# A change to a kernel

A Trainium2 kernel in raw Bass. Each change is traced through the code before it is run; then its result is given, and at the end why.

## The inputs

From the reference program:

~~~python
D_MODEL = 1024
BATCH = 1
SEQ = 256
DEPTH = 2
HEAD_DIM = 64
N_DIFF_HEADS = 4
DIFF_V_DIM = 2 * HEAD_DIM
DIFF_QK = N_DIFF_HEADS * 2 * HEAD_DIM
DIFF_WIDTH = N_DIFF_HEADS * DIFF_V_DIM
N_FOX_HEADS = 8
FOX_WIDTH = N_FOX_HEADS * HEAD_DIM
N_BUCKETS = 32
MAX_DISTANCE = 128
Q_BLOCK = 128
N_KEYS = 128
N_EXPERTS = N_KEYS * N_KEYS
PEER_HEADS = 8
PEER_TOPK = 16
PEER_QDIM = 256
PEER_HALF = PEER_QDIM // 2
TOKEN_BLOCK = 128
EPS = 1e-6
IN_SIZES = (DIFF_QK, DIFF_QK, DIFF_WIDTH, FOX_WIDTH, FOX_WIDTH, FOX_WIDTH, N_FOX_HEADS, D_MODEL, D_MODEL)
IN_WIDTH = sum(IN_SIZES)
N_META = 16
BLOCK = 128
MLA_HEADS = 4
Q_LORA = 256
KV_LORA = 256
QK_NOPE = 128
QK_ROPE = 64
QK_HEAD = QK_NOPE + QK_ROPE
V_HEAD = 128
MLA_WIDTH = MLA_HEADS * V_HEAD
RET_HEADS = 4
RET_HEAD = 128
RET_WIDTH = RET_HEADS * RET_HEAD
MIX_WIDTH = MLA_WIDTH + RET_WIDTH
IN_SIZES_2 = (Q_LORA, KV_LORA, QK_ROPE, RET_WIDTH, RET_WIDTH, RET_WIDTH, RET_WIDTH)
N_IN = sum(IN_SIZES_2)
ROPE_BASE = 10000.0
def setup_inputs(seed=0):
    out = dict(first_inputs(seed))
    for name, value in second_inputs(seed + 1).items():
        if name != "x":
            out[name + "_2"] = value
    return out
def setup_inputs(seed=0):
    import zlib
    import numpy as np
    out = dict(_drawn_inputs(seed))
    spreads = {}
    factors = {'norm2_g': 4.837,
     'q_a_norm_g_2': 6.656,
     'kv_a_norm_g_2': 2.85,
     'q_norm_g_2': 6.089,
     'k_norm_g_2': 6.881,
     'mla_out_norm_g_2': 3.222,
     'ret_norm_g_2': 5.749,
     'ret_norm_b_2': 5.63,
     'ffn_norm_g_2': 3.385}
    for name, (base, spread) in spreads.items():
        noise = np.random.default_rng([zlib.crc32(name.encode()), seed]).standard_normal(out[name].shape)
        drawn = base * np.exp(spread * noise) if base else spread * noise
        out[name] = __import__('jax').numpy.asarray(drawn.astype(out[name].dtype))
    for name, factor in factors.items():
        out[name] = (out[name] * factor).astype(out[name].dtype)
    return out
~~~

## The kernel

This version passes the check below. Parts that the changes do not touch are left out, as marked.

~~~python
import math
from contextlib import ExitStack
import numpy as np
import concourse.bass as bass
from concourse import mybir
ALU = mybir.AluOpType
ACT = mybir.ActivationFunctionType
AX = mybir.AxisListType
F32 = mybir.dt.float32
U32 = mybir.dt.uint32
P = 128
D = 1024
KC = D // P
# ... lines 14 to 25 left out
PH = 8
TOPK = 16
NEXP = 128 * 128
SLOTS = PH * TOPK
RANKS = [(0, 1, 16), (1, 1, 8), (2, 1, 5), (3, 1, 4), (4, 1, 3), (5, 3, 2), (8, 8, 1)]
CAND = sum(n * m for _, n, m in RANKS)
# ... lines 32 to 40 left out
GB = 4
UB = 2 * GB
PAIRS = PH // 2
PART = 2 * TOPK
GROUPS = PART // GB
BANKS = 4
C1_N1, C1_N2, C1_SUB, C1_LAM, C1_BF, C1_LI, C1_FF, C1_KEY = 0, 8, 16, 17, 273, 274, 276, 340
NC1 = 596
C2_N1, C2_N2, C2_QA, C2_KVA, C2_QG, C2_KG, C2_MO, C2_RG, C2_RB, C2_KPE = 0, 8, 16, 18, 20, 22, 24, 28, 32, 36
NC2 = C2_KPE + KC * 64
K_ID, K_FLIP, K_CEN, K_PM, K_PR, K_MASK, K_IOTA, K_OH = 0, 128, 256, 384, 512, 576, 960, 1010
NK1 = K_OH + 384
K2_D, K2_CR, K2_SR, K2_CM, K2_SM, K2_MASK = 0, 1088, 1360, 1632, 1904, 2176
NK2 = K2_MASK + T2
GROUPS_A = (["st1", "bc1", "dq", "dk", "dv", "fq", "fk", "ff", "fv"] + [f"gate{t}" for t in range(4)]
            + ["fo0", "dst", "fo1", "dbc", "do0", "do1", "out0", "out1", "st2", "bc2", "hn0", "hn1"]
            + ["wq0", "s0", "wq1", "wq2", "s1", "wq3", "s2", "s3"])
NG = len(GROUPS_A)
GA = {n: i for i, n in enumerate(GROUPS_A)}
FREED = {"bc1": ("a_h", KC), "bc2": ("a_h", 2 * KC), "dbc": ("a_y", 1), "fo0": ("a_fo", 1), "fo1": ("a_fo", 2),
         "do0": ("a_do", 1), "do1": ("a_do", 2), "out0": ("a_x", 1), "out1": ("a_x", 2)}
EVACS = [n for n in GROUPS_A if n not in FREED]
FREED.update({n: ("a_evac", i + 1) for i, n in enumerate(EVACS)})
PER_TILE = {"a_pj": NG, "a_evac": len(EVACS), "a_sq": 5, "a_s": MAPS, "a_t": DH + FH, "a_o": DH + FH, "a_e": MAPS,
            "a_pt": DH + FH, "a_or": DH + FH, "a_misc": 2, "a_h": 2 * KC, "a_sr": MAPS, "a_p": MAPS, "a_y": 3,
            "a_fo": 2, "a_do": 2, "a_x": 2, "a_c": 1, "a_z": 1, "a_r": 3}
LAST_GROUP = (["dq", "dk", "dv", "fq", "fk", "fv"] + [f"gate{t}" for t in range(4)] + ["fo1", "do1", "out0", "out1"]
# ... lines 68 to 73 stand in the diff
UNIT = {2 * h + 1: h for h in range(DH)} | {2 * DH + h: DH + h for h in range(FH)}
T0 = META + P
LATE = 4
def groups2(t, l):
    return ((["fst", "fbc"] if l == 0 else []) + ["st1", "bc1", "cqA", "cqB", "kpe", "qnA", "qnB", "sa", "qrA", "qrB", "knA", "knB", "v"]
            + (["vm"] if t == 0 else []) + ["rqA", "rqB", "sqk", "rkA", "kbA", "kbB", "kfA", "kfB", "rkB", "rv"]
            + (["rvm"] if t == 0 else []) + ["sm", "rgA", "mbA", "mbB", "sr", "rgB", "rbA", "rbB"]
            + [f"out{c}" for c in "ABCD"] + ["st2", "bc2"] + [f"{x}{j}" for j in range(FC // 2) for x in "gu"]
            + [f"dn{c}" for c in range(KC)])
def squares2(l):
    return ((["f0", "f1"] if l == 0 else []) + [f"n{i}" for i in range(4)] + ["cqA", "cqB", "kpe", "qnA", "qnB", "qrA", "qrB", "knA", "knB"]
            + ["mo", "ro"] + [f"m{i}" for i in range(4)])
def roots2(l):
    return (["f"] if l == 0 else []) + ["n1", "kv", "q", "k", "m", "r", "n2"]
UNITS2 = [(t, l) for t in range(2) for l in range(DEPTH)]
FREED2 = {"fbc": ("b_f", KC), "bc1": ("b_h", KC), "bc2": ("b_h", 2 * KC), "rqA": ("b_rot", 1), "rqB": ("b_rot", 2),
          "rkA": ("b_rot", 3), "rkB": ("b_rot", 4), "kbA": ("b_kr", 1), "kbB": ("b_kr", 2), "kfA": ("b_kn", 1), "kfB": ("b_kn", 2),
          "rv": ("b_rv", 1), "rvm": ("b_rv", 2), "rgA": ("b_rg", 1), "rgB": ("b_rg", 2), "mbA": ("b_y", 2), "mbB": ("b_y", 4),
          "rbA": ("b_ty", 2), "rbB": ("b_ty", 4)}
FREED2.update({f"out{c}": ("b_x", i + 1) for i, c in enumerate("ABCD")})
FREED2.update({f"dn{c}": ("b_x", c + 5) for c in range(KC)})
FREED2.update({f"g{j}": ("b_g", j + 1) for j in range(FC // 2)})
FREED2.update({f"u{j}": ("b_act", j + 1) for j in range(FC // 2)})
EVACS2 = {(t, l): [n for n in groups2(t, l) if n not in FREED2] for t, l in UNITS2}
S_USES = {0: ["meta", "m0", "m1", "m2", "r0", "m3", "r1", "r2", "r3"], 1: ["m0", "m1", "m2", "r0", "m3", "r1", "r2", "r3"]}
O_USES = ["m0", "m1", "r0", "m2", "r1", "m3", "r2", "r3"]
TURNS2 = {0: ["meta", "m0", "m1", "m2", "m3"], 1: ["m0", "m1", "m2", "m3"]}
# ... lines 101 to 110 left out
BASE = {n: [sum(per_unit(n, t, l) for t, l in UNITS2[:v]) for v in range(len(UNITS2) + 1)] for n in PER_UNIT}
Q0 = [UNITS * NG + sum(len(groups2(t, l)) for t, l in UNITS2[:v]) for v in range(len(UNITS2) + 1)]
# ... lines 113 to 119 left out
def spread_over(cost, slots):
    total, at, out = sum(cost), 0.0, []
# ... lines 122 to 125 left out
SLOT2 = spread_over(COST2 * 2, PAIRS * GROUPS)
def program(nc, x_in, meta_in, ws, c1_in, c2_in, fin_g, rel, k1_in, k2_in, eu, ev, out):
    with ExitStack() as ctx:
        def sem(name):
            return ctx.enter_context(nc.semaphore(name))
# ... lines 131 to 133 left out
            def sb(name, shape, dt=F32):
                return stack.enter_context(nc.sbuf_tensor(name, shape, dt))
            return sb
        def part(buf, at, *shape):
            n = math.prod(shape)
            v = buf[:, at:at + n]
            names = "abc"[:len(shape)]
            if len(shape) == 1:
                return v
            return v.rearrange(f"p ({' '.join(names)}) -> p {' '.join(names)}",
                               **{k: s for k, s in zip(names, shape)})
# ... lines 145 to 148 left out
            def sb(n, shape, dt=F32):
                used[name] += math.prod(shape[1:])
                return base(n, shape, dt)
            return sb
        sb = tensors(ctx)
# ... lines 154 to 159 left out
        ident = kst[:, K_ID:K_ID + P]
        flip = kst[:, K_FLIP:K_FLIP + P]
        mask = kst[:, K_MASK:K_MASK + 384]
        iota = kst[:, K_IOTA:K_IOTA + CAND]
        zeros = eps[:, 2:3].to_broadcast([P, 512])
# ... lines 165 to 190 left out
        sb = region(ctx, "second")
# ... lines 192 to 202 left out
        with ExitStack() as ffn:
            sf = tensors(ffn)
            actT = sf("actT", [P, FC, T0])
            gt = sf("gt", [P, 2, 2, T0])
        cq = sb("cq", [P, 4, T0])
        sqo = cq
        kpg, kro, sqp = sb("kpg", [64, T0]), sb("kro", [64, T0]), sb("sqp", [64, T0])
        rq = sb("rq", [P, RH, T0])
        qn, qr = sb("qn", [P, MH, T0]), sb("qr", [64, MH, T0])
        yT = sb("yT", [P, KC, T0])
        sqc, sqq, sqk, sqm = rq, yT[:, 0:4, :], yT[:, 4:8, :], qn
        soft0 = sb("soft0", [P, 6 * T0])
        nl0, ex0, pr0 = (part(soft0, 2 * T0 * i, 2, T0) for i in range(3))
        rot = soft0[:, 0:4 * T0].rearrange("p (h t) -> p h t", h=4)
        sil = soft0[:, 0:4 * T0].rearrange("p (h t) -> p h t", h=4)
        turned0 = sb("turned0", [P, 4 * P + 2 * T0 + 2 * P])
        pt0, rp0 = part(turned0, 0, 2, 2 * P), part(turned0, 4 * P, 2, T0 + P)
        sqr = part(turned0, 0, 4, T0)
        msoft = sb("msoft", [META, 3, MH * META])
        mcol = sb("mcol", [META, 4, MH])
        if used["first"] > used["second"]:
            sb("spare", [P, used["first"] - used["second"]])
        cosR, sinR = (k2st[:, c:c + T2] for c in (K2_CR, K2_SR))
        cosM, sinM = (k2st[0:64, c:c + T2] for c in (K2_CM, K2_SM))
        mask2 = k2st[:, K2_MASK:K2_MASK + T2]
        with ExitStack() as gather_stage:
# ... lines 229 to 239 stand in the diff
            bestv, bestf, bestp = sb("bestv", [P, 2, TOPK]), sb("bestf", [P, 2, TOPK]), sb("bestp", [P, 2, TOPK], U32)
            gexp, gates, gsum = sb("gexp", [P, 2, TOPK]), sb("gates", [P, PART]), sb("gsum", [P, 2, 2])
            idxf = sb("idxf", [P, PART])
            idx = sb("idx", [P, 2, PART], U32)
            dots, gl, wgt = (sb(n, [P, 2, GB]) for n in ("dots", "gl", "wgt"))
            onehot = urow[0:BUCKETS, 0, 0:384]
            gvec = urow[0:DH, 1, 0:384]
            toeplitz = urow[:, 2, :].rearrange("p (h n) -> p h n", h=DH)
        with ExitStack() as late:
            sb = tensors(late)
            wlate = sb("wlate", [P, LATE, TILE])
            kn1, kr1 = sb("kn1", [P, MH, P]), sb("kr1", [64, MH, P])
            rk1 = sb("rk1", [P, RH, P])
            v1, rv1 = sb("v1", [P, 512]), sb("rv1", [P, 512])
            nl1, ex1, pr1 = (sb(n, [P, 2, T2]) for n in ("nl1", "ex1", "pr1"))
            pt1, rp1 = sb("pt1", [P, 2, 3 * P]), sb("rp1", [P, 2, 3 * P])
        ring = [wring[:, 0, :], wring[:, 1, :], w3[:]]
        PA = [bank("pa0"), bank("pa1")]
        EA = [bank("ea0"), bank("ea1")]
        S = [bank("s0"), bank("s1")]
        PT = bank("ptb")
        O = bank("ob")
        A = {n: sem(n) for n in PER_TILE}
        B = {n: sem(n) for n in PER_UNIT}
# ... lines 264 to 270 stand in the diff
        u_full = [sem(f"u_full{i}") for i in range(UB)]
        v_full = [sem(f"v_full{i}") for i in range(UB)]
        x_full, const_full, meta_full, const2_full = (sem(n) for n in ("x_full", "const_full", "meta_full", "const2_full"))
        memset_done, setup_dve = sem("memset_done"), sem("setup_dve")
        setup_pe, setup_act = sem("setup_pe"), sem("setup_act")
        scratch_out, scratch_in, out_full = sem("scratch_out"), sem("scratch_in"), sem("out_full")
        def window_order(lead, attend, experts, layer2):
            for s in attend(0):
                yield
            e = experts()
            for k in range(lead):
                next(e)
                yield
            for w in range(1, UNITS + 1):
                a = attend(w) if w < UNITS else (s for v in range(DEPTH) for s in layer2(v))
                slots, step = SLOT if w < UNITS else SLOT2, 0
                for slot in range(PAIRS * GROUPS):
                    if not (lead and w == UNITS and slot >= PAIRS * GROUPS - lead):
                        next(e)
                        yield
                    while step < len(slots) and slots[step] <= slot:
                        next(a)
                        step += 1
                        yield
            for k in e:
                yield
            for v in range(DEPTH, 2 * DEPTH):
# ... lines 298 to 357 left out
        def layer2_slot(n):
            if n < DEPTH * TILES2:
                return ring[n % 2], w_full[n % 2], 16 * (UNITS * TILES1 // RING + n // 2 + 1)
# ... lines 361 to 364 left out
            return ring[k - LATE], w_full[k - LATE], 16 * (UNITS * TILES1 // RING + TILES2 + turn)
# ... lines 366 to 371 left out
        def _(sp):
# ... lines 373 to 377 left out
            for n in range(UNITS * TILES1):
# ... lines 379 to 386 left out
            for n in range(2 * DEPTH * TILES2):
                m = n - DEPTH * TILES2
                if n < 2:
                    sp.wait_ge(A["a_pj"], (UNITS - 1) * NG + GA[LAST_GROUP[TILES1 - RING + n]] + 1)
                elif m < 0:
                    sp.wait_ge(A["a_pj"], layer2_taken(n - 2))
                elif m < LATE:
                    sp.wait_ge(e_x, 2 * UNITS)
# ... lines 395 to 405 left out
        def _(pe):
            def attend(u):
# ... lines 408 to 430 left out
                def spread(name, at, k, r):
                    b = group(name)
                    T.wait(pe, "a_r", r)
                    for i in range(k):
                        m = pe.matmul(b[:, i * P:(i + 1) * P], st[:, at + i:at + i + 1].to_broadcast([P, P]), ident,
# ... lines 436 to 451 left out
                def scores(i):
# ... lines 453 to 467 left out
                    if fo:
                        pe.matmul(o, foxc[:, tt * P:(tt + 1) * P], ident[0:FH, j:j + 1].to_broadcast([FH, n]),
                                  start=False, stop=False)
                        m = pe.matmul(o, nsel[:, j:j + 1].to_broadcast([FH, P]), foxc[:, 0:n], start=False, stop=True)
                    T.inc(m, "a_s")
                def turn(v, i):
# ... lines 474 to 476 left out
                    for c in range(tt + 1):
                        m = pe.transpose(PT[:, c * P:(c + 1) * P], pr[:, v % 2, c * P:(c + 1) * P], ident)
# ... lines 479 to 555 left out
                for hf in range(2):
                    b = group(f"hn{hf}")
                    for c in range(4):
                        T.wait(pe, "a_h", KC + 4 * hf + c + 1)
                        m = pe.transpose(b[:, c * P:(c + 1) * P], hA[:, 4 * hf + c, :], ident)
                    T.inc(m, "a_pj")
                yield
                def queries(t):
                    features(f"wq{t}", weights(14 + t, KC), 0, hA, KC)
                def key_scores(t):
                    T.evacuated(pe, f"wq{t}")
                    b = group(f"s{t}")
                    for c in range(4):
                        hp = 4 * t + c
                        m = pe.matmul(b[:, c * P:(c + 1) * P], qT[:, hp, :], kcol[:, hp % 2, :], start=True, stop=True)
                    T.inc(m, "a_pj")
                queries(0)
                key_scores(0)
                yield
                queries(1)
                yield
                queries(2)
                key_scores(1)
                yield
                queries(3)
                key_scores(2)
                key_scores(3)
                yield
            def experts():
# ... lines 585 to 602 stand in the diff
                U = Unit(v)
                t, l, T, main = U.t, U.l, U.T, U.main
                kn, kr, rk = (kn1, kr1, rk1) if t else (kn0[l], kr0[l], rk0[l])
                pr, pt, rp = (pr1, pt1, rp1) if t else (pr0, pt0, rp0)
                def weights(i, kcs, width=TILE):
                    w, full, n = layer2_slot(v * TILES2 + i)
                    pe.wait_ge(full, n)
                    return w[:, 0:width].rearrange("p (k n) -> p k n", k=kcs)
                def group(name):
                    q = U.q(name) - 2
                    if q >= Q0[0]:
                        w = max(i for i in range(v + 1) if Q0[i] <= q)
                        W = Unit(w)
                        before = groups2(W.t, W.l)[q - Q0[w]]
                        W.evacuated(pe, before)
                    else:
                        Tile(UNITS - 1).evacuated(pe, GROUPS_A[q - (UNITS - 1) * NG])
                    return U.bank(name)
                def done(m):
                    m.then_inc(A["a_pj"], 1)
                def rows(x, k, r=slice(0, P)):
                    return [x[r, k, main]] + ([] if t else [x[r, k, 0:P]])
                def column_sums(name, squares, summed=None):
                    b = group(name)
                    n = summed or 1
                    for s in range(U.c):
                        for i in range(n):
# ... lines 630 to 634 left out
                def spread(name, r, heads):
# ... lines 636 to 638 left out
                    for i, at in enumerate(heads):
                        if not t:
                            pe.matmul(b[:, i * T:i * T + META], stb[:, at[1]:at[1] + 1].to_broadcast([P, P]), ident[:, 0:META],
                                      start=True, stop=True)
                        m = pe.matmul(b[:, i * T + main.start:i * T + main.stop], stb[:, at[0]:at[0] + 1].to_broadcast([P, P]),
                                      ident, start=True, stop=True)
# ... lines 645 to 682 left out
                def meta_turn():
# ... lines 684 to 687 left out
                    for h in range(MH):
                        m = pe.transpose(PT[0:META, h * META:(h + 1) * META], msoft[:, 2, h * META:(h + 1) * META],
                                         ident[0:META, 0:META])
# ... lines 691 to 697 left out
                def turn(h):
                    U.wait(pe, "b_p", h + 1)
                    pt_free(f"m{h}")
                    for i, c in enumerate((0, META, T0)[:2 + t]):
                        m = pe.transpose(PT[:, i * P:(i + 1) * P], pr[:, h % 2, c:c + P], ident)
# ... lines 703 to 759 left out
                if l == 0:
                    b = group("fbc")
                    U.rooted(pe, "f")
                    done(pe.matmul(b[:, 0:P], stb[:, 10:11].to_broadcast([P, P]), ident, start=True, stop=True))
# ... lines 764 to 899 left out
        def _(act):
            def attend(u):
# ... lines 902 to 913 left out
                def deviation(name):
                    T.filled(act, name)
                    b = T.bank(name)
                    act.activation(st[:, 1:2], b[:, 0:1], ACT.Identity, scale=1.0 / D, bias=eps[:, 0:1])
                    T.inc(act.activation(st[:, 0:1], b[:, 0:1], ACT.Sqrt, scale=1.0 / D, bias=eps[:, 0:1]), "a_evac")
# ... lines 919 to 939 left out
                if u >= 2:
                    act.wait_ge(e_x, 2 * (u - 1))
# ... lines 942 to 997 left out
                if u >= 2:
                    act.wait_ge(u_free, SLOTS * (u - 1))
# ... lines 1000 to 1004 left out
                def key_scores(t):
                    if u:
                        act.wait_ge(e_key, PAIRS * (u - 1) + t + 1)
# ... lines 1008 to 1023 left out
                if u == UNITS - 1:
# ... lines 1025 to 1027 left out
            def gate_exps(k):
                act.wait_ge(e_gmax, k + 1)
                act.activation(gexp[:], gexp[:], ACT.Exp).then_inc(gate_exp, 1)
            def experts():
                for k in range(TURNS_E):
                    for g in range(GROUPS):
                        if g == GROUPS - 2 and k + 1 < TURNS_E:
                            gate_exps(k + 1)
                        act.wait_ge(u_free, k * PART + GB * (g + 1))
                        act.activation(gl[:, g % 2, :], dots[:, g % 2, :], ACT.Gelu).then_inc(gelu_done, 1)
                        yield
            def layer2(v):
# ... lines 1040 to 1050 left out
                def deviation(name, k):
                    U.filled(act, name)
                    b = U.bank(name)
                    act.activation(stb[:, 2:2 + k], b[:, 0:k], ACT.Identity, scale=1.0 / D, bias=eps[:, 0:1])
                    U.inc(act.activation(stb[:, 0:k], b[:, 0:k], ACT.Sqrt, scale=1.0 / D, bias=eps[:, 0:1]), "b_evac")
# ... lines 1056 to 1076 left out
                if l == 0:
                    act.wait_ge(e_x, 2 * (3 + t))
# ... lines 1079 to 1221 left out
        def _(dve):
            tt_ = dve.tensor_tensor
            stt = dve.scalar_tensor_tensor
# ... lines 1225 to 1230 left out
            def estep(ins):
                ins.then_inc(e_step, 1)
                settled["e"] += 1
            def esettle():
                dve.wait_ge(e_step, settled["e"])
            def attend(u):
# ... lines 1237 to 1242 left out
                def root(group):
# ... lines 1244 to 1246 left out
                    step(stt(st[:, 3:4], st[:, 1:2], -0.5, st[:, 2:3], ALU.mult, ALU.mult))
                    settle()
                    step(tt_(st[:, 4:5], st[:, 3:4], st[:, 2:3], ALU.mult))
                    settle()
                    T.inc(stt(st[:, 5:6], st[:, 4:5], 1.5, st[:, 2:3], ALU.add, ALU.mult), "a_r")
                def norm(group, gain):
                    T.filled(dve, group)
                    for c in range(KC):
                        T.inc(stt(hA[:, c, :], xT[:, c, tx], cols[:, gain + c:gain + c + 1], T.bank(group)[:, 0:P],
                                  ALU.mult, ALU.mult), "a_h")
                def logits(i):
# ... lines 1258 to 1261 left out
                    T.inc(dve.tensor_tensor_reduce(out=nl[:, i % 2, 0:n], in0=S[i % 2][:, 0:n], in1=b, scale=-1.0,
                                                   scalar=BIG, op0=ALU.add, op1=ALU.min,
                                                   accum_out=nmax[:, i % 2, 0:1]), "a_sr")
                def probs(i):
# ... lines 1266 to 1269 left out
                    if i < 2 * DH and i % 2:
                        step(dve.tensor_scalar(erec[:, p, 0:1], erec[:, p, 0:1], lam[:, 5:6], None, ALU.mult))
                        settle()
                        m = stt(pr[:, v % 2, 0:n], ex[:, p, 0:n], erec[:, p, 0:1], pr[:, v % 2, 0:n], ALU.mult, ALU.add)
# ... lines 1274 to 1278 left out
                if tt == 0:
                    dve.wait_ge(a_cols, 16 * (l + 1))
                    for a in range(2):
                        o = C1_LAM + 128 * a
                        m = dve.tensor_tensor_reduce(out=junk[:, 64 * a:64 * a + 64], in0=cols[:, o:o + 64],
                                                     in1=cols[:, o + 64:o + 128], scale=1.0, scalar=0.0, op0=ALU.mult,
                                                     op1=ALU.add, accum_out=lam[:, a:a + 1])
# ... lines 1286 to 1297 left out
                T.inc(stt(fox[:, 2, :], fox[:, 1, :], -2.0, fox[:, 0, :], ALU.mult, ALU.add), "a_z")
                if tt == 0:
                    dve.wait_ge(a_lexp, l + 1)
                    step(tt_(lam[:, 4:5], lam[:, 3:4], lam[:, 2:3], ALU.subtract))
                    settle()
                    tt_(lam[:, 5:6], lam[:, 4:5], cols[:, C1_LI:C1_LI + 1], ALU.subtract)
                    step(tt_(lam[:, 6:7], cols[:, C1_SUB:C1_SUB + 1], cols[:, C1_LI + 1:C1_LI + 2], ALU.mult))
                T.wait(dve, "a_misc", 2)
                step(tt_(fox[:, 4, :], fox[:, 1, :], fox[:, 4, :], ALU.subtract))
                settle()
                T.inc(dve.tensor_tensor_scan(foxc[:, own], eps[0:FH, 1:2].to_broadcast([FH, P]), fox[:, 4, :],
                                             foxc[:, P - 1:P] if tt else 0.0, ALU.mult, ALU.add), "a_c")
                yield
                if u == 0:
                    dve.wait_ge(setup_pe, 2)
                    for h in range(DH):
                        f = S[h // 2][:, 256 * (h % 2):256 * (h % 2) + 256]
                        tt_(bias[:, h, 0:P], f[:, P:2 * P], mask[:, 0:P], ALU.add)
                        tt_(bias[:, h, P:2 * P], f[:, 0:P], mask[:, P:2 * P], ALU.add)
                        m = tt_(bias[:, h, 2 * P:3 * P], f[:, P:2 * P], mask[:, 2 * P:3 * P], ALU.add)
# ... lines 1318 to 1329 left out
                T.inc(stt(flat(foT[:, 0:4, :]), flat(gate[:, 8:12, :]), 1.0, T.bank("fo0")[:], ALU.add, ALU.mult), "a_fo")
                yield
                T.filled(dve, "fo1")
                T.inc(stt(flat(foT[:, 4:8, :]), flat(gate[:, 12:16, :]), 1.0, T.bank("fo1")[:], ALU.add, ALU.mult), "a_fo")
                T.filled(dve, "dbc")
                T.inc(stt(flat(ydT[:]), flat(ydT[:]), lam[:, 6:7], T.bank("dbc")[:], ALU.mult, ALU.mult), "a_y")
                yield
                T.wait(dve, "a_fo", 2)
                for hf in range(2):
                    c = slice(4 * hf, 4 * hf + 4)
                    T.filled(dve, f"do{hf}")
                    T.inc(stt(flat(mgT[:, c, :]), flat(gate[:, c, :]), 1.0, T.bank(f"do{hf}")[:], ALU.add, ALU.mult), "a_do")
                    T.wait(dve, "a_do", hf + 1)
                    T.inc(tt_(mgT[:, c, :], mgT[:, c, :], foT[:, c, :], ALU.add), "a_y")
                yield
                for hf in range(2):
                    x = xT[:, 4 * hf:4 * hf + 4, tx]
                    T.filled(dve, f"out{hf}")
                    T.inc(stt(x, T.bank(f"out{hf}")[:].rearrange("p (c t) -> p c t", c=4), 0.5, x, ALU.mult, ALU.add), "a_x")
# ... lines 1349 to 1368 left out
            def top16(src, vals, poss):
                for a in range(2):
                    for v, x in zip(vals, src):
                        m = dve.max(v[:, 8 * a:8 * a + 8], x)
                    estep(m)
                    esettle()
                    for v, x, q in zip(vals, src, poss):
                        m = dve.max_index(q[:, 8 * a:8 * a + 8], v[:, 8 * a:8 * a + 8], x)
                    estep(m)
                    if a == 0:
                        esettle()
                        for v, x in zip(vals, src):
                            m = dve.match_replace(x, v[:, 0:8], x, -3e38)
                        estep(m)
                        esettle()
            rows = lambda x, n: [x[:, i, :] for i in range(n)]
            def best_keys(k):
                u, t = divmod(k, PAIRS)
                Tile(u).evacuated(dve, f"s{t}")
                dve.tensor_scalar(eqw[:, 0:4 * P], keys[:, t, :], 1.0, None, ALU.mult)\
                   .then_inc(e_key, 1)
                dve.wait_ge(e_key, k + 1)
                top16(rows(work, 4), rows(topv, 4), rows(topi, 4))
                esettle()
            def best_pairs(k):
                t4 = lambda x: x[:, :, :].rearrange("p (h a) k -> p h a k", a=2)
                dve.tensor_scalar(t4(topf)[:, :, 0, :], t4(topi)[:, :, 0, :], 128.0, float(NEXP * (k // (2 * PAIRS))),
                                  ALU.mult, ALU.add)
                estep(dve.tensor_copy(t4(topf)[:, :, 1, :], t4(topi)[:, :, 1, :]))
                esettle()
                for dst, src in ((cnd, topv), (cidx, topf)):
                    off = 0
                    for i0, ni, nj in RANKS:
                        m = tt_(dst[:, :, off:off + ni * nj].rearrange("p h (a b) -> p h a b", a=ni),
                                t4(src)[:, :, 0, i0:i0 + ni].unsqueeze(3).to_broadcast([P, 2, ni, nj]),
                                t4(src)[:, :, 1, 0:nj].unsqueeze(2).to_broadcast([P, 2, ni, nj]), ALU.add)
                        off += ni * nj
                estep(m)
                esettle()
                top16(rows(cnd, 2), rows(bestv, 2), rows(bestp, 2))
                esettle()
            def best_experts(k):
# ... lines 1411 to 1425 stand in the diff
                estep(dve.tensor_reduce(gsum[:, 0, :], gexp[:], AX.X, ALU.add))
                esettle()
                estep(dve.reciprocal(gsum[:, 1, :], gsum[:, 0, :]))
                esettle()
                estep(tt_(gates[:].rearrange("p (h k) -> p h k", h=2), gexp[:],
# ... lines 1431 to 1440 stand in the diff
                    for g in range(GROUPS):
                        for i in range(GB):
                            b = GB * (g % 2) + i
                            dve.wait_ge(u_full[b], 16 * (k * (PART // UB) + g // 2 + 1))
# ... lines 1445 to 1465 stand in the diff
                            if g == 3:
                                best_pairs(k + 1)
# ... lines 1468 to 1473 stand in the diff
                t, l, T, c, main = U.t, U.l, U.T, U.c, U.main
                kn, kr, rk = (kn1, kr1, rk1) if t else (kn0[l], kr0[l], rk0[l])
                nl, ex, pr, rp = (nl1, ex1, pr1, rp1) if t else (nl0, ex0, pr0, rp0)
                n = T2 if t else T0
                col = lambda i: cols2[:, i:i + 1]
                two = lambda b, m=P: b[0:m, 0:2 * T].rearrange("p (a n) -> p a n", a=2)
                each = lambda x, k: x.unsqueeze(1).to_broadcast([x.shape[0], k, T])
                def bstep(ins):
                    ins.then_inc(b_step, 1)
                    settled["b"] += 1
                def bsettle():
                    dve.wait_ge(b_step, settled["b"])
                def root(group, k):
                    U.evacuated(dve, group)
                    r, m, a, b = (stb[:, i:i + k] for i in (4, 2, 6, 8))
                    bstep(dve.reciprocal(r, stb[:, 0:k]))
                    bsettle()
                    bstep(stt(a, m, -0.5, r, ALU.mult, ALU.mult))
                    bsettle()
                    bstep(tt_(b, a, r, ALU.mult))
                    bsettle()
                    U.inc(stt(stb[:, 10:10 + k], b, 1.5, r, ALU.add, ALU.mult), "b_r")
                def norm(group, gain):
                    U.filled(dve, group)
                    for i in range(KC):
                        U.inc(stt(hB[:, i, 0:T], xT[:, i, U.x], col(gain + i), U.bank(group)[:, 0:T], ALU.mult, ALU.mult), "b_h")
                def rotate(name, dst, p, k):
# ... lines 1501 to 1503 left out
                    tt_(tmp[64:128], b[0:64], each(sinR[0:64, U.x], 2), ALU.mult)
                    tt_(tmp[0:64], b[64:128], each(sinR[64:128, U.x], 2), ALU.mult)
                    d = dst[:, 2 * p:2 * p + 2, 0:T]
                    U.inc(tt_(d, b, each(cosR[:, U.x], 2), ALU.mult), "b_rot")
                    U.wait(dve, "b_rot", k)
                    U.inc(tt_(d, d, tmp, ALU.add), "b_rr")
                def turn64(dst, src, k):
                    tmp = rot[0:64, 0:k, 0:T]
                    tt_(tmp[32:64], src[0:32], each(sinM[0:32, U.x], k), ALU.mult)
                    bstep(tt_(tmp[0:32], src[32:64], each(sinM[32:64, U.x], k), ALU.mult))
                    bsettle()
                    bstep(tt_(dst, src, each(cosM[:, U.x], k), ALU.mult))
                    bsettle()
                    return tt_(dst, dst, tmp, ALU.add)
                def centered(name, dst, m, k):
                    U.filled(dve, name)
                    b = U.bank(name)[0:m, :].rearrange("p (h e) -> p h e", h=RH)
                    bstep(dve.tensor_reduce(stb[0:m, 130:134], b, AX.X, ALU.add))
                    bsettle()
                    U.inc(stt(dst.rearrange("p (h e) -> p h e", h=RH), stb[0:m, 130:134].unsqueeze(2).to_broadcast([m, RH, P]),
                              -1.0 / P, b, ALU.mult, ALU.add), "b_rv")
# ... lines 1525 to 1528 left out
                def logits(h):
# ... lines 1530 to 1532 left out
                    U.inc(dve.tensor_tensor_reduce(out=nl[:, h % 2, 0:n], in0=b[:, 0:n], in1=mask2[:, T2 - n:T2], scale=-1.0,
                                                   scalar=BIG, op0=ALU.add, op1=ALU.min,
                                                   accum_out=stb[:, 124 + h % 2:125 + h % 2]), "b_sr")
                    U.wait(dve, "b_sr", U.s_use(f"m{h}") + 1)
                    U.inc(tt_(stb[:, 122 + h % 2:123 + h % 2], stb[:, 124 + h % 2:125 + h % 2], stb[:, 32 + h:33 + h], ALU.mult), "b_l")
# ... lines 1538 to 1545 left out
                def decayed(h):
# ... lines 1547 to 1550 left out
                    if t:
                        tt_(rp[0:META, h % 2, 0:P], b[0:META, 0:P], d[0:META, T0:T2], ALU.mult)
                        m = tt_(rp[:, h % 2, P:3 * P], b[:, P:3 * P], d[:, 0:2 * P], ALU.mult)
                    else:
                        tt_(rp[0:META, h % 2, 0:T0], b[0:META, 0:T0], d[0:META, 0:T0], ALU.mult)
                        m = tt_(rp[:, h % 2, T0:T0 + P], b[:, T0:T0 + P], d[:, 0:P], ALU.mult)
                    U.inc(m, "b_sr")
                heads = lambda x: x.rearrange("p (h k) -> p h k", h=MH)
                wide = lambda x: x.unsqueeze(2).to_broadcast([META, MH, META])
                def meta_logits():
# ... lines 1561 to 1564 left out
                    U.inc(tt_(x, b, mask2[0:META, T0:T0 + META].unsqueeze(1).to_broadcast([META, MH, META]), ALU.add), "b_sr")
                    U.wait(dve, "b_sr", 1)
                    bstep(tt_(x, x, wide(stb[0:META, 36:40]), ALU.mult))
                    bsettle()
                    bstep(dve.tensor_reduce(mcol[:, 0, :], x, AX.X, ALU.max))
                    bsettle()
                    U.inc(tt_(x, x, wide(mcol[:, 0, :]), ALU.subtract), "b_ml")
                def meta_probs():
# ... lines 1573 to 1576 left out
                    bstep(dve.tensor_reduce(mcol[:, 1, :], x, AX.X, ALU.add))
# ... lines 1578 to 1580 left out
                    U.inc(tt_(heads(msoft[:, 2, :]), x, wide(mcol[:, 2, :]), ALU.mult), "b_mp")
                def gated(p):
# ... lines 1583 to 1586 left out
                    U.inc(stt(s, s, 1.0, two(U.bank(name)), ALU.add, ALU.mult), "b_rg")
# ... lines 1588 to 1590 left out
                if l == 0:
# ... lines 1592 to 1594 left out
                    for i in range(KC):
                        U.inc(stt(xT[:, i, U.xmain], xT[:, i, U.xmain], fing[:, i:i + 1], U.bank("fbc")[:, 0:P], ALU.mult, ALU.mult),
# ... lines 1597 to 1609 left out
                bstep(turn64(kro[:, 0:T].unsqueeze(1), kpg[:, 0:T].unsqueeze(1), 1))
# ... lines 1611 to 1614 left out
                U.inc(tt_(stb[:, 22:22 + c], stb[:, 20:20 + c], stb[:, 20:20 + c], ALU.mult), "b_r")
# ... lines 1616 to 1627 left out
                for s in range(c):
                    at = 48 + 4 * c + s
                    m = stt(stb[:, 58 + 4 * s:62 + 4 * s], stb[:, 48 + 4 * s:52 + 4 * s], stb[:, 22 + s:23 + s],
                            stb[:, at:at + 1].to_broadcast([P, 4]), ALU.mult, ALU.add)
# ... lines 1632 to 1640 left out
                for p in range(2):
                    name = f"kb{'AB'[p]}"
                    U.filled(dve, name)
                    U.inc(tt_(kr[:, 2 * p:2 * p + 2, 0:T], each(kro[:, 0:T], 2), two(U.bank(name), 64), ALU.mult), "b_kr")
                yield
                for p in range(2):
# ... lines 1647 to 1649 left out
                    U.inc(stt(x, x, col(C2_KG), two(U.bank(name)), ALU.mult, ALU.mult), "b_kn")
# ... lines 1651 to 1679 left out
                for h in range(MH):
                    name = f"mb{'AB'[h // 2]}"
                    U.filled(dve, name)
                    U.inc(stt(yT[:, h, 0:T], yT[:, h, 0:T], col(C2_MO + h), U.bank(name)[:, h % 2 * T:(h % 2 + 1) * T],
# ... lines 1684 to 1688 left out
                for h in range(RH):
# ... lines 1690 to 1692 left out
                    U.inc(stt(x, x, rgb[:, h:h + 1], U.bank(name)[:, h % 2 * T:(h % 2 + 1) * T], ALU.mult, ALU.mult), "b_ty")
                    U.wait(dve, "b_ty", h + 1)
                    U.inc(stt(x, x, rgb[:, 4 + h:5 + h], sil[:, h, 0:T], ALU.add, ALU.mult), "b_y")
                yield
                for i in range(4):
# ... lines 1698 to 1700 left out
                    U.inc(tt_(x, x, two(U.bank(name)), ALU.add), "b_x")
# ... lines 1702 to 1707 left out
                for j in range(FC // 2):
# ... lines 1709 to 1711 left out
                    U.inc(stt(g, g, 1.0, two(U.bank(f"g{j}")), ALU.add, ALU.mult), "b_g")
                    U.wait(dve, "b_g", j + 1)
                    U.filled(dve, f"u{j}")
                    U.inc(tt_(actT[:, 2 * j:2 * j + 2, 0:T], g, two(U.bank(f"u{j}")), ALU.mult), "b_act")
                    yield
                for i in range(KC):
                    U.filled(dve, f"dn{i}")
                    x = xT[:, i, U.x]
                    U.inc(stt(x, U.bank(f"dn{i}")[:, 0:T], 0.5, x, ALU.mult, ALU.add), "b_x")
# ... lines 1721 to 1725 left out
            dve.memset(eps[:, 3:4], EPS * EPS)
            dve.memset(eps[:, 0:1], EPS)
            dve.memset(eps[:, 1:2], 1.0).then_inc(memset_done, 1)
            dve.wait_ge(const_full, 48)
            dve.tensor_scalar(nsel[:], kst[0:FH, K_ID:K_ID + FH], -1.0, None, ALU.mult)
            for _ in window_order(1, attend, experts, layer2):
                pass
        @block.gpsimd
        def _(pool):
            table_u, table_v = (t.rearrange("l e d -> (l e) d") for t in (eu, ev))
            pool.wait_ge(setup_act, 1)
            pool.dma_start(scratch[:], gvec).then_inc(scratch_out, 16)
            pool.wait_ge(scratch_out, 16)
            pool.dma_start(toeplitz, bass.AP(tensor=scratch, offset=0, ap=[[1, P], [384, DH], [1, 256]]))\
                .then_inc(scratch_in, 16)
            def gather(rows, table, k, col, b, full):
                pool.indirect_dma_start(out=rows[:, b, :], out_offset=None, in_=table,
                                        in_offset=bass.IndirectOffsetOnAxis(ap=idx[:, k % 2, col:col + 1], axis=0))\
                    .then_inc(full[b], 16)
            def rows_u(q):
                k, g = divmod(q, GROUPS)
                if g == 0:
                    pool.wait_ge(e_idx, k + 1)
                if q >= 2:
                    pool.wait_ge(u_free, GB * (q - 1))
                for i in range(GB):
                    gather(urow, table_u, k, GB * g + i, GB * (q % 2) + i, u_full)
# ... lines 1753 to 1759 stand in the diff
            for q in range(TURNS_E * GROUPS):
                if q + 1 < TURNS_E * GROUPS:
                    rows_u(q + 1)
                rows_v(q)
def chunks(w, n):
    k = w.shape[0] // P
    return w.reshape(k, P, w.shape[1] // n, n).transpose(2, 1, 0, 3).reshape(w.shape[1] // n, P, k * n)
def wide(t):
    out = np.zeros(t.shape[:-1] + (TILE,), t.dtype)
    out[..., :t.shape[-1]] = t
    return out
def column(v, rows=P):
    return v.reshape(-1, rows).T
def layout_stream(a):
    tiles = []
    for l in range(DEPTH):
        w = a["w_in"][l]
        cut = np.cumsum([512, 512, 512, 512, 512, 512, FH])
        dq, dk, dv_, fq, fk, fv_, ff, gates_ = np.split(w, cut, axis=1)
        for x in (dq, dk, dv_, fq, fk, fv_, gates_):
            tiles.append(chunks(x, 512))
        tiles.append(chunks(a["w_fox_o"][l], 1024))
        tiles.append(chunks(a["w_diff_o"][l], 1024))
        tiles.append(chunks(a["w_out"][l], 512))
        tiles.append(chunks(a["w_query"][l], 512))
    for l in range(DEPTH):
        w = a["w_in_2"][l]
# ... lines 1787 to 1794 left out
        gu = a["w_gate_up_2"][l].reshape(D, 2, DFF // 256, 256).transpose(0, 2, 1, 3).reshape(D, 2 * DFF)
# ... lines 1796 to 1798 left out
def layout_cols1(a):
    out = np.zeros((DEPTH, P, NC1), np.float32)
# ... lines 1801 to 1813 left out
def layout_cols2(a):
    out = np.zeros((DEPTH, P, NC2), np.float32)
# ... lines 1816 to 1827 left out
def constants1():
    k = np.zeros((P, NK1), np.float32)
# ... lines 1830 to 1838 left out
    k[:, K_IOTA:K_IOTA + CAND] = np.arange(CAND)
# ... lines 1840 to 1847 left out
def constants2():
    k = np.zeros((P, NK2), np.float32)
# ... lines 1850 to 1862 left out
def kernel(**inputs):
# ... lines 1864 to 1889 left out
    return np.ascontiguousarray(got.transpose(2, 1, 0).reshape(1, SEQ, D))
~~~

## The check

Each version is built for the chip and then run in the instruction-level simulator with its race detector on. The run must end, and the outputs must be finite and agree with the reference within bounds. A version can fail by a data race, a semaphore race, a deadlock, NaN or inf, wrong values, a read of memory that it has not written, or a refusal by the build. The simulator fills memory that was never written with NaN and refuses most reads of bytes that still belong to an earlier tile.

## Change 1, to the kernel above

~~~diff
--- before.py
+++ after.py
@@ -68,6 +68,16 @@
               + [f"wq{t}" for t in range(4)])
 UNITS = 2 * DEPTH
 TURNS_E = UNITS * PAIRS
+GROUPS_TILE = PAIRS * GROUPS
+SUMMED = (1, 1, 1, 4)
+PE_ROWS = [GB - SUMMED[q // GROUPS_TILE] for q in range(UNITS * GROUPS_TILE)]
+DIAG_SLOTS = max(PE_ROWS)
+def pe_rows(n):
+    return sum(PE_ROWS[:n])
+def summed_rows(n):
+    return GB * n - pe_rows(n)
+def rows_used(n):
+    return pe_rows(n) + (n - 1) // GROUPS_TILE
 SLOT = ([0, 1, 2, 3, 4, 5, 6, 7] + [8 + i // 2 for i in range(MAPS + 2)]
         + [17, 18, 19, 20, 21, 22, 23, 24] + [25, 26, 28, 30])
 STEPS_A = len(SLOT)
@@ -229,11 +239,12 @@
             sb = tensors(gather_stage)
             urow = sb("urow", [P, UB, D])
             vrow = sb("vrow", [P, UB, D])
-            diag = sb("diag", [P, UB, P])
+            diag = sb("diag", [P, 2 * DIAG_SLOTS, P])
+            acc = sb("acc", [P, D])
             h2n = sb("h2n", [P, 2, D])
             keys = sb("keys", [P, PAIRS, 512])
-            eqw = sb("eqw", [P, PART * CAND])
-            eq = part(eqw, 0, PART, CAND)
+            eqw = sb("eqw", [P, TOPK * CAND])
+            eq = part(eqw, 0, TOPK, CAND)
             work, junk = part(eqw, 0, 4, P), part(eqw, 512, 128)
             cnd, cidx = sb("cnd", [P, 2, CAND]), sb("cidx", [P, 2, CAND])
             topv, topf, topi = sb("topv", [P, 4, TOPK]), sb("topf", [P, 4, TOPK]), sb("topi", [P, 4, TOPK], U32)
@@ -264,7 +275,7 @@
         b_step, b_cols = sem("b_step"), sem("b_cols")
         a_step, a_lam, a_lexp, a_cols = sem("a_step"), sem("a_lam"), sem("a_lexp"), sem("a_cols")
         u_free, v_free = sem("u_free"), sem("v_free")
-        gelu_done, gate_exp = sem("gelu_done"), sem("gate_exp")
+        gelu_done, gate_exp, e_acc = sem("gelu_done"), sem("gate_exp"), sem("e_acc")
         diag_done, e_step, e_gmax, e_idx, e_key, e_x = (sem(n) for n in (
             "diag_done", "e_step", "e_gmax", "e_idx", "e_key", "e_x"))
         w_full = [sem(f"w_full{i}") for i in range(RING + LATE)]
@@ -585,18 +596,27 @@
                 for u in range(UNITS):
                     if u:
                         pe.wait_ge(e_x, 2 * u)
-                    for n in range(2):
-                        pe.matmul(EA[n][:], ident, zeros, start=True, stop=False)
-                    for g in range(PAIRS * GROUPS):
-                        for i in range(GB):
+                    by_rows = SUMMED[u] < GB
+                    if by_rows:
+                        for n in range(2):
+                            pe.matmul(EA[n][:], ident, zeros, start=True, stop=False)
+                    for g in range(GROUPS_TILE):
+                        q = u * GROUPS_TILE + g
+                        for i in range(PE_ROWS[q]):
                             b = GB * (g % 2) + i
-                            s = u * SLOTS + g * GB + i
-                            pe.wait_ge(diag_done, s + 1)
-                            pe.wait_ge(v_full[b], 16 * (s // UB + 1))
-                            final = g == PAIRS * GROUPS - 1 and i == GB - 1
+                            pe.wait_ge(diag_done, pe_rows(q) + i + 1)
+                            pe.wait_ge(v_full[b], 16 * (q // 2 + 1))
                             for c in range(KC):
                                 m = pe.matmul(EA[c // 4][:, (c % 4) * P:(c % 4 + 1) * P], vrow[:, b, c * P:(c + 1) * P],
-                                              diag[:, b, :], start=False, stop=final and c % 4 == 3)
+                                              diag[:, DIAG_SLOTS * (q % 2) + i, :], start=False, stop=False)
+                            m.then_inc(v_free, 1)
+                        if q == UNITS * GROUPS_TILE - 1:
+                            yield
+                        if g == GROUPS_TILE - 1:
+                            pe.wait_ge(e_acc, summed_rows(q + 1))
+                            for c in range(KC):
+                                m = pe.matmul(EA[c // 4][:, (c % 4) * P:(c % 4 + 1) * P], acc[:, c * P:(c + 1) * P], ident,
+                                              start=not by_rows, stop=not by_rows or c % 4 == 3)
                             m.then_inc(v_free, 1)
                         yield
             def layer2(v):
@@ -1411,15 +1431,14 @@
                 estep(dve.tensor_copy(bestf[:], bestp[:]))
                 tt_(gexp[:], bestv[:], bestv[:, :, 0:1].to_broadcast([P, 2, TOPK]), ALU.subtract).then_inc(e_gmax, 1)
                 esettle()
-                estep(tt_(eq, iota.unsqueeze(1).to_broadcast([P, PART, CAND]),
-                          bestf[:, :, :].rearrange("p h k -> p (h k)").unsqueeze(2).to_broadcast([P, PART, CAND]),
-                          ALU.is_equal))
-                esettle()
-                e4 = eq.rearrange("p (h k) c -> p h k c", h=2)
-                estep(tt_(e4, e4, cidx[:, :, :].unsqueeze(2).to_broadcast([P, 2, TOPK, CAND]), ALU.mult))
-                esettle()
-                estep(dve.tensor_reduce(idxf[:], eq, AX.X, ALU.add))
-                esettle()
+                for h in range(2):
+                    estep(tt_(eq, iota.unsqueeze(1).to_broadcast([P, TOPK, CAND]),
+                              bestf[:, h, :].unsqueeze(2).to_broadcast([P, TOPK, CAND]), ALU.is_equal))
+                    esettle()
+                    estep(tt_(eq, eq, cidx[:, h, :].unsqueeze(1).to_broadcast([P, TOPK, CAND]), ALU.mult))
+                    esettle()
+                    estep(dve.tensor_reduce(idxf[:, TOPK * h:TOPK * h + TOPK], eq, AX.X, ALU.add))
+                    esettle()
                 dve.tensor_scalar(idx[:, k % 2, :], idxf[:], 0.0, None, ALU.add).then_inc(e_idx, 1)
             def pair_gates(k):
                 dve.wait_ge(gate_exp, k + 1)
@@ -1431,10 +1450,24 @@
                           gsum[:, 1, :].unsqueeze(2).to_broadcast([P, 2, TOPK]), ALU.mult))
                 esettle()
             def expert_sum(u):
-                dve.wait_ge(v_free, SLOTS * (u + 1))
+                dve.wait_ge(v_free, pe_rows((u + 1) * GROUPS_TILE) + u + 1)
                 for hf in range(2):
                     x = xT[:, 4 * hf:4 * hf + 4, tokens_of(u % 2)]
                     tt_(x, x, EA[hf][:].rearrange("p (c t) -> p c t", c=4), ALU.add).then_inc(e_x, 1)
+            def sum_rows(q):
+                for i in range(PE_ROWS[q], GB):
+                    b, w = GB * (q % 2) + i, wgt[:, q % 2, i:i + 1]
+                    n = summed_rows(q) + i - PE_ROWS[q]
+                    dve.wait_ge(v_full[b], 16 * (q // 2 + 1))
+                    if n:
+                        dve.wait_ge(e_acc, n)
+                    if n == summed_rows(q // GROUPS_TILE * GROUPS_TILE):
+                        if q:
+                            dve.wait_ge(e_x, 2 * (q // GROUPS_TILE))
+                        m = dve.tensor_scalar(acc[:], vrow[:, b, :], w, None, ALU.mult)
+                    else:
+                        m = stt(acc[:], vrow[:, b, :], w, acc[:], ALU.mult, ALU.add)
+                    m.then_inc(e_acc, 1)
             def experts():
                 for k in range(TURNS_E):
                     u = k // PAIRS
@@ -1445,21 +1478,23 @@
                             dve.tensor_tensor_reduce(out=urow[:, b, :], in0=urow[:, b, :], in1=h2n[:, u % 2, :],
                                                      scale=1.0, scalar=0.0, op0=ALU.mult, op1=ALU.add,
                                                      accum_out=dots[:, g % 2, i:i + 1]).then_inc(u_free, 1)
+                        q = k * GROUPS + g
                         if g == 0:
                             pair_gates(k)
-                            if k and k % PAIRS == 0:
-                                expert_sum(u - 1)
-                        dve.wait_ge(gelu_done, k * GROUPS + g + 1)
-                        if k or g >= 2:
-                            dve.wait_ge(diag_done, k * PART + GB * (g - 1))
+                        if q:
+                            sum_rows(q - 1)
+                        dve.wait_ge(gelu_done, q + 1)
+                        if q >= 2:
+                            dve.wait_ge(diag_done, pe_rows(q - 1))
                         estep(tt_(wgt[:, g % 2, :], gl[:, g % 2, :], gates[:, GB * g:GB * g + GB], ALU.mult))
                         esettle()
-                        if k or g >= 2:
-                            dve.wait_ge(v_free, k * PART + GB * (g - 1))
-                        for i in range(GB):
-                            b = GB * (g % 2) + i
-                            dve.tensor_scalar(diag[:, b, :], ident, wgt[:, g % 2, i:i + 1], None, ALU.mult)\
+                        if q >= 2 and PE_ROWS[q]:
+                            dve.wait_ge(v_free, rows_used(q - 1))
+                        for i in range(PE_ROWS[q]):
+                            dve.tensor_scalar(diag[:, DIAG_SLOTS * (q % 2) + i, :], ident, wgt[:, q % 2, i:i + 1], None, ALU.mult)\
                                .then_inc(diag_done, 1)
+                        if q and q % GROUPS_TILE == 0:
+                            expert_sum(u - 1)
                         if k + 1 < TURNS_E:
                             if g == 2:
                                 best_keys(k + 1)
@@ -1468,6 +1503,7 @@
                             if g == 4:
                                 best_experts(k + 1)
                         yield
+                sum_rows(TURNS_E * GROUPS - 1)
                 expert_sum(UNITS - 1)
             def layer2(v):
                 U = Unit(v)
@@ -1753,7 +1789,8 @@
             def rows_v(q):
                 k, g = divmod(q, GROUPS)
                 if q >= 2:
-                    pool.wait_ge(v_free, GB * (q - 1))
+                    pool.wait_ge(v_free, rows_used(q - 1))
+                    pool.wait_ge(e_acc, summed_rows(q - 1))
                 for i in range(GB):
                     gather(vrow, table_v, k, GB * g + i, GB * (q % 2) + i, v_full)
             rows_u(0)
~~~

### Trace

1. The diff, hunk by hunk.
   - Module constants: `GROUPS_TILE`, `SUMMED`, `PE_ROWS`, `DIAG_SLOTS`, `pe_rows`, `summed_rows`, `rows_used`.
   - SBUF: `diag` changes from 8 to `2 * DIAG_SLOTS` slots, `acc` [P, 1024] is new, `eqw` and `eq` are halved.
   - Semaphore `e_acc` is new.
   - PE `experts`: fewer row matmuls, new `diag` indices, a closing transpose-by-identity of `acc` into `EA`, one more yield.
   - DVE `best_experts`: the one-hot lookup runs per half.
   - DVE `expert_sum`: new `v_free` count. `sum_rows`: new.
   - DVE `experts`: new waits, and `expert_sum` moves later.
   - Pool `rows_v`: new `v_free` count, plus an `e_acc` wait.

2. Constants. PART = 32, GB = 4, GROUPS = 8, PAIRS = 4, UNITS = 4, so `GROUPS_TILE` = 32 and q runs 0..127. `PE_ROWS` is 3 for q < 96 and 0 after; `DIAG_SLOTS` = 3. `pe_rows(32)` = 96, `pe_rows(96)` = `pe_rows(128)` = 288. `summed_rows(32)` = 32, `summed_rows(96)` = 96, `summed_rows(128)` = 224.

3. Space. In floats per partition `diag` goes 1024 to 768, `acc` adds 1024, and `eqw` goes 1600 to 800 (CAND = 16+8+5+4+3+6+8 = 50). The net is -32 floats, so the stage shrinks by 128 bytes. `work` takes 512 floats and `junk` ends at 640, both within 800.

4. Does `v_free` reach what its waiters expect? PE adds one per row and one per tile after `acc`. `rows_used(31)` = 93 + 0. `rows_used(32)` = 96 + 0, reached by group 31's rows before the `acc` increment. `rows_used(33)` = 99 + 1 = 100, reached after group 32's rows. `rows_used(96)` = 290, `rows_used(97)` = 291, and `rows_used(127)` = 288 + 3 = 291. `expert_sum` waits 97 for u = 0, 291 for u = 2 and 292 for u = 3; PE's last value is 288 + 4 = 292. The counts agree. The Trainium skill's tensor-engine page says matmuls complete in program order, so the increment on the last of eight covers both banks.

5. `acc` on DVE. For q = 0: i = 3, b = 3, n = 0, and `tensor_scalar` writes all of `acc`, so nothing unwritten is read. For q = 1: b = 7, n = 1, wait `e_acc` 1, then `stt` accumulates. For q = 32: n = 32 = `summed_rows(32)`, so there is a wait on `e_x` 2 and a fresh write. For q = 96: i = 0..3, n = 96..99, and only n = 96 restarts. For q = 127: n = 220..223, final `e_acc` 224. Each read of `acc` waits for the previous write. That matters because the skill's vector-engine page says the DRAIN alone does not make a same-engine read-after-write safe.

6. Can the restart at q = 32 overwrite `acc` while PE reads it? PE waits `e_acc` 32 and issues eight matmuls, the last raising `v_free` to 97. DVE's `expert_sum(0)` in step 32 waits 97, and `sum_rows(32)` runs in step 33. Closed by `dve.wait_ge(v_free, pe_rows((u + 1) * GROUPS_TILE) + u + 1)`.

7. `wgt` reuse. Step q writes `wgt[q % 2]`, which group q-2's diag and `sum_rows(q - 2)` read. The diag readers are covered by `dve.wait_ge(diag_done, pe_rows(q - 1))`. The sum readers are covered because `sum_rows(q - 1)`, earlier in the same step, waits `e_acc >= summed_rows(q - 1)` for its first row. Every unit has at least one summed row, so that wait always exists. The value read in `sum_rows(q - 1)` was settled in step q-1 by `esettle()`. `g % 2` equals `q % 2` because GROUPS is 8.

8. `vrow` reuse. `rows_v(q)` overwrites group q-2's slots. PE's readers are covered by `rows_used(q - 1)`, DVE's by `e_acc >= summed_rows(q - 1)`. At q = 97: 290 for `v_free`, meaning all 288 rows read, and `e_acc` 96. At q = 98: `e_acc` 100, covering the four rows of group 96. `v_full` waits: slot 0 at q = 96 wants 16*49, and q = 0, 2, ..., 96 is 49 gathers. Closed.

9. `diag` reuse. Slots are 3*(q%2)+i, at most 5 of 6. PE reads the same index after `diag_done >= pe_rows(q) + i + 1`; DVE rewrites after `v_free >= rows_used(q - 1)`. Closed.

10. `idx` reuse, which used to rest on the old waits. `best_experts(k + 1)` in step 8k+4 overwrites what the gathers up to q = 8k-1 read. Row 3 of 8k-1 was waited on by DVE itself through `v_full` in step 8k. Up to k = 11, rows 0..2 are covered by `v_free >= rows_used(8k+3)`, since PE waited on `v_full` first. For k = 12 that `v_free` wait is skipped because `PE_ROWS[100]` is 0, but `expert_sum(2)` in step 96 waited 291; for k = 13 and 14 DVE itself waited on `v_full` for rows 0..2 too, in `sum_rows`. Closed.

11. PSUM. Units 0..2 start with the zero matmul over both banks, accumulate with `start=False`, and stop on `c % 4 == 3`. Unit 3 issues no zero matmul; each of the eight `acc` matmuls uses `start=True, stop=True` on its own 128 columns. The skill's PSUM page says a start clears bits, not data, for the bank, and nothing accumulates there afterwards. `acc` columns against `ident` give feature by token, the layout `expert_sum` reads. PE enters each unit after `e_x` 2u, so `EA` has been read.

12. Deadlock at a tile end. PE at q = 31 waits `e_acc` 32, posted by `sum_rows(31)` in DVE step 32. With `window_order(1, ...)` DVE runs step 32 in w = 1 slot 31. Its inputs are u rows of group 32 (`e_idx` 5, from step 28), `gate_exp` 5, and `v_full` of `rows_v(31)`, which needs `rows_used(30)`, that is PE group 29. None needs PE past group 31's rows. Had `expert_sum` stayed before `sum_rows`, it would have waited for itself; it now stands after. Group 32's diag waits only 93. DVE step 34 waits 100, needing PE group 32, which needs `e_x` 2 from step 32. No cycle.

13. The last tile. PE's extra yield before the `e_acc` 224 wait makes its 128th `next` stop there. DVE's 128th `next` ends step 127, and `sum_rows(127)` follows only in `for k in e`, after the layer-2 steps. PE runs those steps before its wait too, so the two engines meet. PE's own lead is in left-out lines, but the total of 128 calls does not depend on it. `rows_v(127)` needs `v_free` 291 and `e_acc` `summed_rows(126)` = 216, both already reachable.

14. Does the later stage alias `acc` too early? ACT at layer 2, t = 1, waits `e_x` 8, and the weight loader waits `e_x, 2 * UNITS`; both follow 292. Layer 2 at t = 0 waits 6, from `expert_sum(2)` in step 96, before window 4.

15. `best_experts` per half. `eq` is [P, 16, 50]; iota, `bestf[:, h, :]` and `cidx[:, h, :]` broadcast to that shape. The reduce is settled before h = 1 rewrites `eq` and before `idxf` is read. Other users of `eqw` in left-out lines cannot be checked; the visible ones fit.

16. Operands: `tensor_scalar` and `stt` take fp32 SBUF tiles at partition 0 and a [P, 1] scalar, legal on VectorE. `acc` as stationary operand is 128 columns.

17. Weighing: no fault was found. The riskiest new access is DVE's rewriting of `acc` at q = 32, 64 and 96 against PE's read, closed by the `v_free` wait in `expert_sum`. The next is the ordering at tile ends, closed by the moved `expert_sum` and the extra yield. The forecast is a pass; the remaining doubt is the left-out lines.

Verdict before the run: it passes the check (chance of passing: 88 in 100).

### Result

The version passed the check. It also gave the right result on a Trainium2 chip.

## Why change 1 passed

A near version deadlocked:

~~~text
DeadlockException: Deadlock detected!
simulate(): machine quiescent with 39 timeline(s) still parked — deadlock:
  Core 0: DVE waits for PE, PE waits for DVE.
  Core 0: DVE is stuck at I-18001 (TensorScalarPtr, kernel.py:1754): a_pj (Sem100) is 270 and must b
~~~

From that version to this one:

~~~diff
--- before.py
+++ after.py
@@ -611,4 +611,6 @@
                                               diag[:, DIAG_SLOTS * (q % 2) + i, :], start=False, stop=False)
                             m.then_inc(v_free, 1)
+                        if q == UNITS * GROUPS_TILE - 1:
+                            yield
                         if g == GROUPS_TILE - 1:
                             pe.wait_ge(e_acc, summed_rows(q + 1))
~~~

The easiest place to break is the end of the last tile on PE. There `pe.wait_ge(e_acc, summed_rows(q + 1))` wants 224. DVE posts the last four of these in `sum_rows(TURNS_E * GROUPS - 1)`, which stands after its 128th yield.

In `window_order` the windows call `next(e)` exactly 128 times: lead + 96 + (32 - lead). The rest of `experts` runs only in `for k in e:`, after the interleaved layer-2 steps of `layer2(0)` and `layer2(1)`. DVE therefore cannot post 224 until those steps are done, and they need PE's matmuls.

The line that keeps this right is the `yield` under `if q == UNITS * GROUPS_TILE - 1:`. PE yields 127 times for q = 0..126, and its 128th `next` stops at the new yield. The wait falls into `for k in e:`.

The near version lacks only that yield, so its 128th `next` ran into the wait while layer-2 steps remained. The message says `DVE waits for PE, PE waits for DVE`, with DVE stuck on `a_pj` at 270. Since `UNITS * NG` is 132, that is layer-2 work. The message does not print PE's instruction. The diff supplies it: the added yield moves only the `e_acc` wait and the eight matmuls behind it, and with them moved the deadlock is gone.

The rule comes from the code: a wait must not precede, in its engine's own order, work that its poster still needs.

The trace in hindsight. Step 13 decided it: it counted 128 calls, put PE's stop at the extra yield and DVE's `sum_rows(127)` after the layer-2 steps. The near version's deadlock bears it out. Recounted: `rows_used(126)` is 288 + 3 = 291, `summed_rows(126)` is 504 - 288 = 216, the last `e_acc` is 224, and the last `v_free` is 292.

Step 13 left PE's lead open as a left-out line; the total is 128 for any lead up to 32. Step 15 left the unseen users of `eqw` open; the simulator pass settles them for the simulator, and the chip run shows only a right result there.

To carry over. When a generator interleaved with other work gains a wait at its end, count its yields against the scheduler's calls, and check that the poster can post before the remaining interleaved work needs the waiting engine.
